# A change to a kernel

A Trainium2 kernel in raw Bass. Each change is traced through the code before it is run; then its result is given, and at the end why.

## The inputs

From the reference program:

~~~python
D_MODEL = 1024
BATCH = 1
SEQ = 256
DEPTH = 1
HEAD_DIM = 64
NSA_HEADS = 8
NSA_KV_GROUPS = 2
NSA_HPG = NSA_HEADS // NSA_KV_GROUPS
NSA_WIDTH = NSA_HEADS * HEAD_DIM
NSA_KV_COLS = NSA_KV_GROUPS * HEAD_DIM
FOX_HEADS = 8
FOX_WIDTH = FOX_HEADS * HEAD_DIM
CMP_BLOCK = 32
CMP_STRIDE = 16
CMP_HIDDEN = 256
SEL_BLOCK = 64
SEL_TOPN = 16
SEL_Q_BLOCK = 32
WINDOW = 512
Q_BLOCK = 128
N_EXPERTS = 32
TOP_K = 4
D_FF = D_MODEL
SWIGLU_LIMIT = 7.0
SWIGLU_ALPHA = 1.702
RMS_EPS = 1e-6
NEG_INF = -1e30
FORCED_SCORE = 1e9
S1 = NSA_WIDTH
S2 = S1 + 6 * NSA_KV_COLS
S3 = S2 + 3 * NSA_HEADS
S4 = S3 + 3 * FOX_WIDTH
S5 = S4 + FOX_HEADS
D_IN = S5 + 2 * D_MODEL
kernel_name = 'hybrid_nsa_fox_moe_block'
~~~

The reference program's inputs, by name, type and shape:

~~~text
x: float32 [1, 256, 1024]
g_attn: float32 [1, 1024]
w_in: float32 [1, 1024, 4896]
qn_nsa: float32 [1, 64]
kn_cmp: float32 [1, 64]
kn_sel: float32 [1, 64]
kn_win: float32 [1, 64]
pos_cmp_k: float32 [1, 32, 64]
w_ck1: float32 [1, 2048, 256]
b_ck1: float32 [1, 256]
w_ck2: float32 [1, 256, 64]
b_ck2: float32 [1, 64]
pos_cmp_v: float32 [1, 32, 64]
w_cv1: float32 [1, 2048, 256]
b_cv1: float32 [1, 256]
w_cv2: float32 [1, 256, 64]
b_cv2: float32 [1, 64]
b_nsa_gate: float32 [1, 24]
qn_fox: float32 [1, 64]
kn_fox: float32 [1, 64]
b_forget: float32 [1, 8]
w_up_nsa: float32 [1, 512, 1024]
w_up_fox: float32 [1, 512, 1024]
b_merge: float32 [1, 2048]
w_out: float32 [1, 1024, 1024]
g_mlp: float32 [1, 1024]
w_router: float32 [1, 1024, 32]
b_router: float32 [1, 32]
w_e_gate: float32 [1, 32, 1024, 1024]
b_e_gate: float32 [1, 32, 1024]
w_e_up: float32 [1, 32, 1024, 1024]
b_e_up: float32 [1, 32, 1024]
w_e_down: float32 [1, 32, 1024, 1024]
b_e_down: float32 [1, 32, 1024]
~~~

## The kernel

This version passes the check below. Parts that the changes do not touch are left out, as marked.

~~~python
from contextlib import ExitStack
import concourse.bass as bass
from concourse import mybir
ALU = mybir.AluOpType
ACT = mybir.ActivationFunctionType
F32 = mybir.dt.float32
F32R = mybir.dt.float32r
I32 = mybir.dt.int32
AX = mybir.AxisListType
P = 128
T = 256
NT = T // P
D = 1024
KD = D // P
# ... lines 15 to 19 left out
NC = 16
CMP_BLOCK, CMP_STRIDE = 32, 16
E = 32
C = 64
ROUNDS = T // C
TOPK = 4
# ... lines 26 to 32 left out
IN_HEADS = EX_SLOTS
STEPS = 4
# ... lines 35 to 41 left out
def build(nc, a, out):
    with ExitStack() as ctx:
        def sb(name, shape, dt=F32):
            return ctx.enter_context(nc.sbuf_tensor(name, shape, dt))
        def sem(name):
            return ctx.enter_context(nc.semaphore(name))
        banks = [ctx.enter_context(nc.psum_tensor(f"bank{i}", [P, 512], F32)) for i in range(4)]
        bank45 = ctx.enter_context(nc.psum_tensor("bank45", [P, 2, 512], F32))
        bank67 = ctx.enter_context(nc.psum_tensor("bank67", [P, 2, 512], F32))
        PJ = [banks[0], banks[1]]
        S = [banks[2], banks[3]]
        TB = [bank45[:, 0, :], bank45[:, 1, :]]
        OB = [bank67[:, 0, :], bank67[:, 1, :]]
        LAST_BANKS = [[OB, [banks[1], banks[2]]], [TB, [banks[3], banks[0]]]]
# ... lines 56 to 62 stand in the diff
            hT_hi, hT_lo = (parts.enter_context(nc.sbuf_tensor(n, [P, KD, T], F32R)) for n in ("hT_hi", "hT_lo"))
        ring = sb("ring", [P, EX_SLOTS, 4096])
        spare = sb("spare", [P, 2, 4096])
        x = sb("x", [P, NT, D])
        with ExitStack() as parts:
            oT_hi = parts.enter_context(nc.sbuf_tensor("oT_hi", [P, 4, 2, T], F32R))
        xn = sb("xn", [P, NT, D])
# ... lines 70 to 72 left out
        with ExitStack() as parts:
            parts.enter_context(nc.sbuf_tensor("expert_rows", [P, 1536], F32))
            bias_parts = parts.enter_context(nc.sbuf_tensor("bias_parts", [P, 2, 512], F32R))
        OT_PLACE = (0, 3, 1, 2)
        heads = sb("heads", [P, 7200])
        hT = heads[:, 4096:6144].rearrange("p (k t) -> p k t", t=T)
        e_bias = heads[:, 2048:3072].rearrange("p (m n) -> p m n", m=2)
        late = ring[:, 6, :]
        work = sb("work", [P, 2304])
# ... lines 82 to 85 left out
        w_r = sb("w_r", [P, KD, E])
        ident = sb("ident", [P, P])
        causal = sb("causal", [P, T])
        upto = sb("upto", [P, P])
        before = upto
        ones = sb("ones", [P, P])
# ... lines 92 to 94 left out
        slot_no = sb("slot_no", [P, C])
# ... lines 96 to 98 left out
        in_tile = sb("in_tile", [P, NT * E])
        round_off = sb("round_off", [P, ROUNDS])
        total_i = sb("total_i", [1, 3], I32)
        e_sel = sb("e_sel", [P, 2, 2 * C], F32R)
        sel_cols = sb("sel_cols", [P, 2, E])
        less_hi = sb("less_hi", [P, 1])
        gain_m = sb("gain_m", [P, KD])
# ... lines 106 to 131 left out
        ex_lead = [hflat_x[:, 512 * i:512 * i + 512].rearrange("p (k s) -> p k s", s=2 * C) for i in range(2)]
        ex_tail = hflat_x[:, 1024:1536].rearrange("p (k s) -> p k s", s=2 * C)
# ... lines 134 to 151 left out
        gate = sm_(48, "p (t n) -> p t n", t=NT)
# ... lines 153 to 158 left out
        above = sm_(64, "p (t e) -> p t e", t=NT)
        tot = sm_(8)
        b_router = sm_(E)
# ... lines 162 to 175 left out
        equal = work[:, 256:320].rearrange("p (t e) -> p t e", t=NT)
        count = work[:, 320:384].rearrange("p (t e) -> p t e", t=NT)
        chosen = work[:, 384:448].rearrange("p (t e) -> p t e", t=NT)
        comb = work[:, 448:512].rearrange("p (t e) -> p t e", t=NT)
        hot = work[:, 1536:1792].rearrange("p (t u s) -> p t u s", t=NT, u=2)
# ... lines 181 to 183 left out
        logits = work[:, 1472:1536].rearrange("p (t e) -> p t e", t=NT)
        x_in = [sem(f"x_in{t}") for t in range(NT)]
        vec_in, small_in, ebias_in, bdown_in, out_sent = map(sem, (
            "vec_in", "small_in", "ebias_in", "bdown_in", "out_sent"))
        gain_rows_in, kv_lead_in, w_c2_in, w_r_in = map(sem, ("gain_rows_in", "kv_lead_in", "w_c2_in", "w_r_in"))
        gain_turned, gain_kept = sem("gain_turned"), sem("gain_kept")
        ring_in = [sem(f"ring_in{i}") for i in range(EX_SLOTS)] + [sem("in_heads")]
        spare_in = [sem(f"spare_in{i}") for i in range(2)]
        vrow_set, pool_step, consts_made = map(sem, ("vrow_set", "pool_step", "consts_made"))
        mean_made, inv_made = sem("mean_made"), sem("inv_made")
        order_made = sem("order_made")
        v_step, a_step, v_loop_step = sem("vector_step"), sem("scalar_step"), sem("vector_loop_step")
        vec_turned, vec_kept = sem("vec_turned"), sem("vec_kept")
        xn_made, xn_turned, hT_made = sem("xn_made"), sem("xn_turned"), sem("hT_made")
        hT_hi_made, hT_lo_made = sem("hT_hi_made"), sem("hT_lo_made")
        hi_made, chunk_used = sem("hi_made"), sem("chunk_used")
        lo_made, lo_made_v = sem("low_made_by_gpsimd"), sem("low_made_by_vector")
        proj_done, proj_read_a, proj_read_v = sem("proj_done"), sem("proj_read_a"), sem("proj_read_v")
        gates_kept, gates_tanh, f_abs, f_exp, f_ln, f_neg = map(sem, (
            "gates_kept", "gates_tanh", "f_abs", "f_exp", "f_ln", "f_neg"))
        f_summed, f_placed = sem("f_summed"), sem("f_placed")
        kv_turned, blk_made, hid_done, hid_in, hid_tanh, hid_made, hid_rows, hid_turned = map(sem, (
            "kv_turned", "blk_made", "hid_done", "hid_in", "hid_tanh", "hid_made", "hid_rows", "hid_turned"))
        ck_done, ck_kept, ck_turned, ck_ready = map(sem, ("ck_done", "ck_kept", "ck_turned", "ck_ready"))
        turned, kept_a, kept_v = sem("turned"), sem("kept_a"), sem("kept_v")
        cs_done, cs_max, cs_exp, cp_made, cp_turned, cpT_made = map(sem, (
            "cs_done", "cs_max", "cs_exp", "cp_made", "cp_turned", "cpT_made"))
        s_done, s_max, p_made, p_scaled, p_turned, pT_made, o_done = map(sem, (
            "s_done", "s_max", "p_made", "p_scaled", "p_turned", "pT_made", "o_done"))
        merge_done, merge_made = sem("merge_done"), sem("merge_made")
        oT_hi_made, oT_lo_made, up_done, y_made, yT_hi_made, yT_lo_made, out_used, out_done = map(sem, (
            "oT_hi_made", "oT_lo_made", "up_done", "y_made", "yT_hi_made", "yT_lo_made", "out_used",
            "out_done"))
        squared, xn_ready, summed, lg_moved, lg_exp, comb_made = map(sem, ("squared", "xn_ready", "summed", "lg_moved", "lg_exp", "comb_made"))
        lg_done, sel_made, pos_done, route_made, comb_turned, combT_made = map(sem, (
            "lg_done", "sel_made", "pos_done", "route_made", "comb_turned", "combT_made"))
# ... lines 220 to 225 stand in the diff
        g_made, sig_made, up_read, eh_made, eh_turned, ehT_made = map(sem, (
            "g_made", "sig_made", "up_read", "eh_made", "eh_turned", "ehT_made"))
        y_kept, spread_done, added, rows_added = map(sem, (
            "y_kept", "spread_done", "added", "rows_added"))
        last_in = {m: sem(f"last_quarter_of_{m}_in") for m in ("up", "down")}
        last_down, last_spread, last_added = sem("last_down_half"), sem("last_spread"), sem("last_added")
        def gain_of(r):
            return vcol[:, r:r + 1]
        WIDE = [([q_tok[:, t, i] for t in range(NT)], qT[:, i, :], scaled[:, 16 + i:17 + i]) for i in range(4)] \
            + [([k[:, t] for t in range(NT)], kT, gain_of(row)) for k, kT, row in ((ks_tok, ksT, R_KS), (kw_tok, kwT, R_KW))]
        N_WIDE = len(WIDE)
        UNITS = [(fk_tok, fkT, 2 * i, gain_of(R_KF)) for i in range(4)] \
# ... lines 238 to 241 left out
        INVERTED = [rr[:, 0:1], rr[:, 1:2]] + [rrq[:, 0:G]] * 4 + [rrq] * 5 + [ck_r[0:NC, :], rrq] \
            + [rr[:, 0:1], rr[:, 1:2]]
# ... lines 244 to 268 left out
        for name, pieces, k, n in BLOCKS:
            s = slot_of[name]
            place = heads if s == IN_HEADS else ring[:, s, :]
# ... lines 272 to 276 left out
        MERGE, UP, OUT, N_PIECES = N_SPLIT, N_SPLIT + 16, N_SPLIT + 16 + KD, N_SPLIT + 16 + 2 * KD
# ... lines 278 to 297 left out
        def split_piece(j):
# ... lines 299 to 310 left out
            kk = j - OUT
# ... lines 312 to 323 left out
        def ex_place(m, h, u, first=False):
# ... lines 325 to 333 left out
        def col(ap, n):
            return ap.unsqueeze(2).to_broadcast([ap.shape[0], ap.shape[1], n])
        @block.sync
        def _(sp):
# ... lines 338 to 352 left out
            for r0, name in ((R_QN, "qn_nsa"), (R_KC, "kn_cmp"), (R_KS, "kn_sel"), (R_KW, "kn_win"),
                             (R_QF, "qn_fox"), (R_KF, "kn_fox")):
                n = G if r0 in (R_QN, R_KC, R_KS, R_KW) else 1
                sp.dma_start(vrow[r0:r0 + 1, 0:n * DH].rearrange("r (u d) -> r u d", u=n),
                             a[name].unsqueeze(1).to_broadcast([1, n, DH])).then_inc(vec_in, 16)
# ... lines 358 to 361 left out
            def load_late():
                sp.dma_start(w_c2[:, 0, :, :], a["w_ck2"][0].rearrange("(c p) n -> p c n", p=P)).then_inc(w_c2_in, 16)
                sp.dma_start(w_c2[:, 1, :, :], a["w_cv2"][0].rearrange("(c p) n -> p c n", p=P)).then_inc(w_c2_in, 16)
                sp.dma_start(w_r[:, :, :], a["w_router"][0].rearrange("(k p) n -> p k n", p=P)).then_inc(w_r_in, 16)
                sp.dma_start(gain_m[:, :].rearrange("p (h k) -> p h k", h=2),
                             a["g_mlp"][0].rearrange("(h p k) -> p h k", h=2, p=P)).then_inc(gain_in, 16)
# ... lines 368 to 378 left out
            def load_spares():
                for h in range(2):
                    sp.dma_start(spare[:, h, :], source("gate", h, E - STEPS)).then_inc(spare_in[h], 16)
# ... lines 382 to 387 left out
            def expert_body(base, u, last=False, ends=False):
# ... lines 389 to 397 left out
                for i, (m, h, back) in enumerate(BODY):
                    if last and m == "gate":
                        continue
                    place = ex_place(m, h, u - back)
                    first = isinstance(it, int) and it == 1
# ... lines 403 to 405 left out
                    elif first and (m, h) == ("up", 0):
                        sp.wait_ge(half_done["gate"], 1)
# ... lines 408 to 450 left out
            sp.wait_ge(half_done["gate"], total)
            load_quarters("down", E - 1, ex_place("down", 1, STEPS - 1))
            xo = x[:, :, :].rearrange("p t (h c n) -> p t h c n", h=2, c=2)
            for c in range(2):
                for t in range(NT):
                    sp.wait_ge(last_added, 2 * NT * c + 2 * t + 2)
                    dst = out[0, P * t:P * t + P, :].rearrange("p (h c n) -> p h c n", h=2, c=2)
                    sp.dma_start(dst[:, :, c, :], xo[:, t, :, c, :]).then_inc(out_sent, 16)
            sp.wait_ge(out_sent, 64)
        @block.gpsimd
        def _(pool):
            n = [0]
            def step(ins):
                n[0] += 1
                ins.then_inc(pool_step, 1)
                pool.wait_ge(pool_step, n[0])
# ... lines 467 to 494 left out
            def invert():
# ... lines 496 to 498 left out
                nc.gpsimd.tensor_tensor(r, r, minus_half[0:r.shape[0], 0:r.shape[1]], ALU.pow).then_inc(inv_made, 1)
# ... lines 500 to 529 left out
        def _(act):
            n = [0]
            def step(ins):
                n[0] += 1
                ins.then_inc(a_step, 1)
                act.wait_ge(a_step, n[0])
# ... lines 536 to 547 left out
            def keep_high_tile(t, j):
                act.wait_ge(hT_made, 2 * t + j + 1)
                k, q = slice(4 * j, 4 * j + 4), slice(P * t, P * t + P)
                nc.scalar.activation(hT_hi[:, k, q], hT[:, k, q], ACT.Copy).then_inc(hT_hi_made, 1)
# ... lines 552 to 567 left out
            def keep_unit_a(n):
                act.wait_ge(turned, n + 1)
                if n < N_WIDE:
                    _, dst, gain = WIDE[n]
                    ins = nc.scalar.activation(dst, TB[0][:, 0:T], ACT.Copy, scale=gain)
                else:
                    _, dst, h0, gain = UNITS[n - N_WIDE]
# ... lines 575 to 585 left out
            for i in range(12):
# ... lines 587 to 607 left out
                elif b == 1:
# ... lines 609 to 611 left out
                    if t == 1:
                        act.wait_ge(gates_kept, 2)
                        nc.scalar.activation(gate[:, :, :], gates[:, :, 0:24], ACT.Tanh, scale=0.5).then_inc(gates_tanh, 1)
# ... lines 615 to 667 left out
            for kk in range(4, KD):
                act.wait_ge(out_used, kk - 3)
# ... lines 670 to 676 left out
            for t in range(NT):
                act.wait_ge(inv_made, N_INV - NT + t + 1)
# ... lines 679 to 684 left out
            def keep_hot(done):
                act.wait_ge(hotw_turned, done)
                nc.scalar.activation(hotT, bank45[:, 1, 0:T].rearrange("p (t q) -> p t q", t=NT), ACT.Copy).then_inc(hotT_made, 1)
            def keep_y(done):
                act.wait_ge(mat_done["down"], done)
                nc.scalar.activation(e_y, banks[3][:, :], ACT.Copy).then_inc(y_kept, 1)
# ... lines 691 to 709 left out
        def _(dve):
            n = [0]
            def step(ins):
                n[0] += 1
                ins.then_inc(v_step, 1)
                dve.wait_ge(v_step, n[0])
            n_inv = [0]
            def row_mean(t):
                dve.wait_ge(squared, t + 1)
                nc.vector.tensor_scalar(rr[:, t:t + 1], ss[:, t:t + 1], 1.0 / D, EPS, ALU.mult, ALU.add).then_inc(mean_made, 1)
            def norm_row_tile(t):
                n_inv[0] += 1
                dve.wait_ge(inv_made, n_inv[0])
                nc.vector.tensor_scalar(xn[:, t, :], x[:, t, :], rr[:, t:t + 1], None, ALU.mult).then_inc(xn_made, 1)
            def keep_hT_tile(gain_col, bank_list, base, t, js=(0, 1)):
                for j in js:
                    dve.wait_ge(xn_turned, base + 2 * t + j + 1)
                    nc.vector.tensor_tensor(hT[:, 4 * j:4 * j + 4, P * t:P * t + P],
                                            bank_list[2 * t + j][:, :].rearrange("p (k q) -> p k q", k=4),
                                            col(vcol[:, gain_col + 4 * j:gain_col + 4 * j + 4], P), ALU.mult).then_inc(hT_made, 1)
# ... lines 730 to 733 left out
            nc.vector.tensor_copy(vcol[:, R_GA:R_GA + KD], TB[0][:, 0:KD]).then_inc(gain_kept, 1)
            dve.wait_ge(gain_kept, 1)
            keep_hT_tile(R_GA, [PJ[0], PJ[1], S[0], S[1]], 0, 0)
            def keep_low_tile(t, js=(0, 1)):
                q = slice(P * t, P * t + P)
                for j in js:
# ... lines 740 to 742 left out
                    nc.vector.tensor_tensor(hT_lo[:, ks, q], hT[:, ks, q], hT_hi[:, ks, q], ALU.subtract).then_inc(hT_lo_made, 1)
# ... lines 744 to 757 left out
            def head_mean(i, n_heads):
# ... lines 759 to 761 left out
                nc.vector.tensor_scalar(rrq[:, 0:n_heads], ssq[:, 0:n_heads], 1.0 / DH, EPS, ALU.mult, ALU.add).then_inc(mean_made, 1)
                n_inv[0] += 1
            def head_scale(i, c0, n_heads, dst):
                dve.wait_ge(inv_made, n_inv[0])
                nc.vector.tensor_tensor(dst, PROJ[i][:, c0:c0 + n_heads * DH].rearrange("p (h d) -> p h d", d=DH),
                                        col(rrq[:, 0:n_heads], DH), ALU.mult).then_inc(proj_read_v, 1)
# ... lines 768 to 777 left out
            def make_blocks(v):
                dve.wait_ge(kv_turned, v + 1)
                tb = TB[v].rearrange("p (g t) -> p g t", g=G)
                for par in range(2):
                    lo = 64 * par
                    for half in range(2):
# ... lines 784 to 787 left out
                        dst = blk[v][lo:lo + 64, 8 * half:8 * half + 8, :, 0:NC - 1].rearrange("p m g i -> p g i m")
# ... lines 789 to 804 left out
            def scale_q(t):
                dve.wait_ge(inv_made, n_inv[0])
# ... lines 807 to 817 left out
            nc.vector.tensor_copy(hid_a, S[0][:, 0:P]).then_inc(hid_rows, 1)
# ... lines 819 to 835 left out
            def keep_unit(n):
                dve.wait_ge(turned, n + 1)
                if n < N_WIDE:
                    _, dst, gain = WIDE[n]
                    ins = nc.vector.tensor_scalar(dst, TB[1][:, 0:T], gain, None, ALU.mult)
                else:
                    _, dst, h0, gain = UNITS[n - N_WIDE]
# ... lines 843 to 849 left out
            nc.vector.scalar_tensor_tensor(out=hflat, in0=hid_b, scalar=1.0, in1=hid_a, op0=ALU.add, op1=ALU.mult).then_inc(hid_made, 1)
            head_scale(7, 0, HF, fk_tok[:, 1, :, 0:DH])
            dve.wait_ge(f_summed, 1)
            nc.vector.tensor_tensor(before[:, :], upto[:, :], ident[:, :], ALU.subtract).then_inc(order_made, 1)
            nc.vector.tensor_copy(b_router, OB[0][:, 32:64])
            nc.vector.tensor_copy(fk_tok[:, :, :, DH], OB[0][:, 0:16].rearrange("p (t h) -> p t h", t=NT)).then_inc(f_placed, 1)
# ... lines 856 to 864 left out
            nc.vector.tensor_scalar(ck_r[0:NC, :], ck_ss[0:NC, :], 1.0 / DH, EPS, ALU.mult, ALU.add).then_inc(mean_made, 1)
# ... lines 866 to 868 left out
            dve.wait_ge(inv_made, n_inv[0] - 1)
            nc.vector.tensor_tensor(ck64.rearrange("p (g d) -> p g d", g=G), S[1][0:NC, 0:P].rearrange("p (g d) -> p g d", g=G),
                                    col(ck_r[0:NC, :], DH), ALU.mult)
            nc.vector.tensor_copy(vc16, S[1][0:NC, P:2 * P]).then_inc(ck_kept, 1)
# ... lines 873 to 894 left out
            nc.vector.tensor_tensor(c3, c3, col(csum, NC), ALU.subtract).then_inc(cs_max, 1)
# ... lines 896 to 905 left out
            nc.vector.tensor_tensor(c3, c3, col(csum, NC), ALU.mult).then_inc(cp_made, 1)
            keep_unit(9)
            dve.wait_ge(cp_turned, 1)
            nc.vector.tensor_copy(cpT, S[1][:, 0:T].rearrange("p (t q) -> p t q", t=NT)).then_inc(cpT_made, 1)
            keep_unit(11)
            keep_unit(13)
            def row_max(i, u):
# ... lines 913 to 919 left out
                nc.vector.tensor_tensor_reduce(sm[u][:, P:384], S[u][:, P:384], mask[:, :], scale, -NEG * 2,
                                               ALU.add, ALU.min, nmx[:, u, 1:2]).then_inc(s_max, 1)
            def keep_pT(m):
                dve.wait_ge(p_turned, m + 1)
                nc.vector.tensor_copy(prT[m % 2], TB[m % 2][:, 0:384]).then_inc(pT_made, 1)
# ... lines 925 to 962 left out
            for c in range(KD):
# ... lines 964 to 966 left out
                step(nc.vector.scalar_tensor_tensor(out=nsa, in0=mergeT[:, c, :], scalar=1.0, in1=nsa, op0=ALU.add, op1=ALU.mult))
                nc.vector.tensor_tensor(nsa, tmp_up, nsa, ALU.add).then_inc(y_made, 1)
# ... lines 969 to 973 left out
            step(nc.vector.tensor_reduce(sel_cols[:, :, :], ident[:, :].rearrange("p (h q e) -> p h e q", h=2, q=2), AX.X, ALU.add))
            step(nc.vector.tensor_reduce(less_hi[:, :], ident[:, :].rearrange("p (h q e) -> p h q e", h=2, q=2)[:, :, 1, :],
                                         AX.XY, ALU.add))
            step(nc.vector.tensor_scalar(less_hi[:, :], less_hi[:, :], -1.0, None, ALU.mult))
            for e in range(2):
                last = nc.vector.tensor_copy(e_sel[:, e, :].rearrange("p (h s) -> p h s", h=2),
                                             sel_cols[:, :, e:e + 1].to_broadcast([P, 2, C]))
                last.then_inc(sel_ready, 1)
# ... lines 982 to 984 left out
            for m in range(2):
                nc.vector.scalar_tensor_tensor(out=bias_parts[:, m, :], in0=bias_hi[:, m, :], scalar=less_hi[:, 0:1],
                                               in1=e_bias[:, m, :], op0=ALU.mult, op1=ALU.add).then_inc(bias_made, 1)
                dve.wait_ge(bias_made, m + 1)
            keep_low(dve, nc.vector, OUT + 6, lo_made_v)
            keep_low(dve, nc.vector, OUT + 7, lo_made_v)
            def add_out(t, h):
                return nc.vector.scalar_tensor_tensor(out=x[:, t, 512 * h:512 * h + 512], in0=(S, TB)[t][h][:, :], scalar=0.5,
                                                      in1=x[:, t, 512 * h:512 * h + 512], op0=ALU.mult, op1=ALU.add)
            def mean_of(t):
                nc.vector.tensor_scalar(rr[:, t:t + 1], ss[:, t:t + 1], 1.0 / D, EPS, ALU.mult, ALU.add).then_inc(mean_made, 1)
                n_inv[0] += 1
            dve.wait_ge(out_done, 1)
            add_out(0, 0)
            add_out(0, 1).then_inc(summed, 1)
            dve.wait_ge(last_half, 1)
            add_out(1, 0).then_inc(summed, 1)
            out_banks = [PJ[0], PJ[1], OB[0], OB[1]]
# ... lines 1003 to 1046 stand in the diff
            for t in range(NT):
                last = nc.vector.tensor_tensor(rt[:, :, :, t], above[:, t, :].unsqueeze(1).to_broadcast([P, ROUNDS, E]),
                                               col(round_off[:, :], E), ALU.add)
# ... lines 1050 to 1055 stand in the diff
            for r in range(2, ROUNDS):
                step(nc.vector.scalar_tensor_tensor(out=tot[:, 1:2], in0=tot[:, 0:1], scalar=float(C * r), in1=tot[:, 1:2],
                                                    op0=ALU.is_gt, op1=ALU.add))
            step(nc.vector.tensor_scalar(tot[:, 2:3], tot[:, 1:2], float(E), float(E), ALU.mult, ALU.add))
            nc.vector.tensor_scalar(tot[:, 3:4], tot[:, 2:3], -1.0, None, ALU.add)
            step(nc.vector.tensor_scalar(tot[:, 4:5], tot[:, 2:3], -float(E), None, ALU.add))
            nc.vector.tensor_copy(total_i[:, :], tot[0:1, 2:5]).then_inc(route_made, 1)
            def expert(it, u, first, ends=False):
                k = [0]
                def chain(ins):
                    k[0] += 1
                    ins.then_inc(v_loop_step, 1)
                    dve.wait_ge(v_loop_step, it * CHAIN + k[0])
                rv = route[:, :].rearrange("p (s j) -> p s j", j=4)
                rcols = rv[:, it:it + 4, :] if isinstance(it, int) else rv[:, bass.ds(it, 4), :]
# ... lines 1071 to 1077 stand in the diff
                        for i in range(2):
                            j = 4 * (2 + i) + t
                            last = nc.vector.tensor_scalar(hot[:, t, i, :], slot_no[:, :], now[:, j:j + 1], None, ALU.is_equal)
                        last.then_inc(hot_made, 1)
                if not first:
                    dve.wait_ge(hotw_turned, it)
                for t in range(NT):
                    last = nc.vector.tensor_scalar(hotw[:, t, :, :], slot_no[:, :].unsqueeze(1).to_broadcast([P, 2, C]),
                                                   now[:, t:t + 1], now[:, 2 + t:3 + t], ALU.is_equal, ALU.mult)
                last.then_inc(hotw_made, 1)
                if not first and not ends:
                    next_sel(it, u)
                dve.wait_ge(mat_done["gate"], it + 1)
                nc.vector.tensor_scalar(e_g, banks[1][:, :], LIMIT, None, ALU.min).then_inc(g_made, 1)
                if not first:
                    add_rows(it - 1, 2 if ends else 4)
                dve.wait_ge(mat_done["up"], it + 1)
                if ends:
                    dve.wait_ge(sig_made, it + 1)
                    for i in range(2):
                        rows_u, rows_g, rows_s, up = (w.rearrange("q (p k) -> q p k", k=4)[:, :, 2 * i:2 * i + 2]
                                                      for w in (e_u, e_g, e_sig, banks[2][:, :]))
                        step(nc.vector.tensor_scalar(rows_u, up, LIMIT, -LIMIT, ALU.min, ALU.max))
                        step(nc.vector.scalar_tensor_tensor(out=rows_u, in0=rows_u, scalar=1.0, in1=rows_g, op0=ALU.add, op1=ALU.mult))
# ... lines 1102 to 1104 left out
                nc.vector.tensor_scalar(e_u, banks[2][:, :], LIMIT, -LIMIT, ALU.min, ALU.max).then_inc(up_read, 1)
                dve.wait_ge(up_read, it + 1)
                dve.wait_ge(g_made, it + 1)
                chain(nc.vector.scalar_tensor_tensor(out=e_u, in0=e_u, scalar=1.0, in1=e_g, op0=ALU.add, op1=ALU.mult))
# ... lines 1109 to 1112 left out
            def keep_hT(done):
                dve.wait_ge(eh_turned, done)
                nc.vector.tensor_copy(e_hT, bank45[:, 0, :].rearrange("p (k h s) -> p k h s", h=2, s=C)).then_inc(ehT_made, 1)
            def next_sel(it, u):
                e1 = (it + 1) & (E - 1)
                sel = sel_cols[:, :, e1:e1 + 1] if isinstance(e1, int) else sel_cols[:, :, bass.ds(e1, 1)]
                dve.wait_ge(half_done["up"], it)
                nc.vector.tensor_copy(e_sel[:, (u + 1) % 2, :].rearrange("p (h s) -> p h s", h=2),
                                      sel.to_broadcast([P, 2, C])).then_inc(sel_ready, 1)
            def keep_x(i, u):
                if u % 2 == 0:
# ... lines 1124 to 1132 stand in the diff
                    t, h = j // 2, j % 2
                    dve.wait_ge(spread_done, i * 4 + j + 1)
# ... lines 1135 to 1142 stand in the diff
            dve.wait_ge(route_made, 1)
            total = dve.value_load(total_i[0:1, 0:1], min_val=E, max_val=ROUNDS * E)
            for u in range(1, STEPS):
                expert(u, u, False)
            more = dve.value_load(total_i[0:1, 2:3], min_val=0, max_val=ROUNDS * E - E)
            last_base = dve.snap(dve.to_reg(more + (E - STEPS)), min_val=E - STEPS, max_val=ROUNDS * E - STEPS)
            with dve.Fori(STEPS, last_base, STEPS) as base:
# ... lines 1150 to 1153 left out
            for i in range(2):
                dve.wait_ge(eh_turned, total + i)
                nc.vector.tensor_copy(e_hT[:, 2 * i:2 * i + 2], LAST_TURN[i][:, 256 * i:256 * i + 256].rearrange(
                    "p (k h s) -> p k h s", h=2, s=C)).then_inc(ehT_made, 1)
            add_rows(last_base + (STEPS - 2), 4, 2)
            for c in range(2):
                for t in range(NT):
                    for h in range(2):
                        dve.wait_ge(last_spread, 2 * NT * c + 2 * t + h + 1)
                        o = 512 * h + 256 * c
                        nc.vector.tensor_tensor(x[:, t, o:o + 256], x[:, t, o:o + 256], LAST_BANKS[c][t][h][:, 256 * c:256 * c + 256],
                                                ALU.add).then_inc(last_added, 1)
        @block.tensor
        def _(pe):
            mm = nc.tensor.matmul
            def turn_rows(src, t, bank_list):
                for j in range(2):
                    for k in range(4):
                        c = P * (4 * j + k)
                        last = nc.tensor.transpose(bank_list[2 * t + j][:, P * k:P * k + P], src[:, t, c:c + P], ident[:, :])
                    last.then_inc(xn_turned, 1)
            pe.wait_ge(consts_made, 1)
            for _ in range(10):
                mm(OB[0][:, 0:P], ident[:, :], ident[:, :], start=True, stop=True)
            pe.wait_ge(gain_rows_in, 16)
            nc.tensor.transpose(TB[0][:, 0:KD], vrow[0:KD, :], ident[0:KD, 0:KD]).then_inc(gain_turned, 1)
# ... lines 1180 to 1216 left out
            def turn_heads(n):
# ... lines 1218 to 1222 left out
                else:
                    src, dst, h0, gain = UNITS[n - N_WIDE]
# ... lines 1225 to 1249 left out
            nc.tensor.transpose(TB[0][:, 0:R_ALL], vrow[:, :], ident[0:R_ALL, 0:R_ALL]).then_inc(vec_turned, 1)
# ... lines 1251 to 1276 left out
            nc.tensor.transpose(S[0][:, P:2 * P], hid_a, ident[:, :]).then_inc(hid_turned, 1)
# ... lines 1278 to 1282 left out
            mm(OB[0][:, 8:16], upto[:, :], fb[:, 1, :], start=False, stop=True).then_inc(f_summed, 1)
# ... lines 1284 to 1305 left out
            mm(S[1][:, 0:P], spread[:, :], vc16, start=True, stop=True).then_inc(ck_turned, 1)
# ... lines 1307 to 1355 left out
            def scores(i):
                if i < 8:
# ... lines 1358 to 1362 left out
                    for u in range(2):
                        mm(S[u][:, P:384], qT[rows_of(u), i % 4, P:T], kT[rows_of(u), :], start=True, stop=True).then_inc(s_done, 1)
                    return
                for u in range(2):
# ... lines 1367 to 1369 left out
                    mm(S[u][:, P:384], fqT[:, h, P:T], fkT[:, h, :], start=True, stop=True).then_inc(s_done, 1)
# ... lines 1371 to 1438 left out
            def out_piece(kk, t, halves=(0, 1)):
                q, w = slice(P * t, P * t + P), quarter(OUT + kk)
                for h in halves:
                    ps = (S, TB)[t][h][:, :].rearrange("p (a b) -> p a b", b=P)
                    hs = slice(4 * h, 4 * h + 4)
                    mm(ps, yT_hi[:, kk, q], w_hi[:, hs, w], start=(kk == 0), stop=False)
                    mm(ps, yT_lo[:, kk, q], w_hi[:, hs, w], start=False, stop=False)
                    last = mm(ps, yT_hi[:, kk, q], w_lo[:, hs, w], start=False, stop=(kk == KD - 1))
                return last
            for kk in range(4):
                pe.wait_ge(yT_lo_made, kk + 1)
                if kk == 0:
                    pe.wait_ge(yT_lo_made, 4)
                pe.wait_ge(*low_done(OUT + kk + 1))
                out_piece(kk, 0)
                out_piece(kk, 1).then_inc(out_used, 1)
            pe.wait_ge(yT_lo_made, KD)
            for kk in range(4, KD):
                pe.wait_ge(*low_done(OUT + kk + 1))
                last = out_piece(kk, 0)
            last.then_inc(out_done, 1)
            for kk in range(4, KD):
                last = out_piece(kk, 1, (0,))
            last.then_inc(last_half, 1)
            def turn_sums(t, j):
                for k in range(4):
                    c = P * (4 * j + k)
                    last = nc.tensor.transpose(turned_banks[2 * t + j][:, P * k:P * k + P], x[:, t, c:c + P], ident[:, :])
                last.then_inc(xn_turned, 1)
            pe.wait_ge(summed, 1)
            turn_sums(0, 0)
            turn_sums(0, 1)
            for kk in range(4, KD):
                last = out_piece(kk, 1, (1,))
            last.then_inc(out_done, 1)
# ... lines 1474 to 1480 stand in the diff
            pe.wait_ge(w_r_in, 16)
            router(0, 0)
            pe.wait_ge(summed, 3)
            turn_sums(1, 1)
            router(0, 1).then_inc(lg_done, 1)
            router(1, 0)
            router(1, 1).then_inc(lg_done, 1)
# ... lines 1488 to 1501 stand in the diff
                for k in range(4):
                    c = P * (4 * half + k)
                    for t in range(NT):
                        last = mm(bank[:, P * k:P * k + P], xn[:, t, c:c + P], hot[:, t, :, :].rearrange("p u s -> p (u s)"),
                                  start=(t == 0), stop=(t == NT - 1))
                last.then_inc(gathered, 1)
            def product(m, h, bank, lhs, it, base, u, first=False, in_last=False):
                place = ex_place(m, h, u, first)
                if in_last and place in LEFT_OUT:
                    pe.wait_ge(spare_in[h], 16)
                    w = spare[:, h, :].rearrange("p (k n) -> p k n", k=4)
                else:
# ... lines 1514 to 1524 stand in the diff
                        last = mm(bank[C * half:C * half + C, :], lhs(kk), w[:, k, 512 * half:512 * half + 512],
                                  start=(kk == 0 and m == "down"), stop=(kk == KD - 1))
                last.then_inc((half_done, mat_done)[h][m], 1)
            def scatter(i, t, biases=False):
                if biases and t == 0:
                    pe.wait_ge(combT_made, 1)
                    pe.wait_ge(bdown_in, 16)
                if t == 0:
                    pe.wait_ge(y_kept, i + 1)
                    pe.wait_ge(hotT_made, i + 1)
                    if not (isinstance(i, int) and i == 0):
                        pe.wait_ge(rows_added, i * 2)
                for h in range(2):
                    if t == 1:
                        pe.wait_ge(added, i * 2 + h + 1)
                    if biases:
                        mm(bank67[:, h, :], combT[:, t, :], b_down[:, 512 * h:512 * h + 512], start=True, stop=False)
                    mm(bank67[:, h, :], hotT[C * h:C * h + C, t, :], e_y[C * h:C * h + C, :], start=not biases, stop=True).then_inc(spread_done, 1)
            def x_of(u):
                c = C * (u % 2)
                return lambda kk: (ex_lead[(u // 2) % 2][:, kk, c:c + C] if kk < 4 else ex_tail[:, kk - 4, c:c + C])
            def h_of(kk):
                return e_hT[:, kk % 4, kk // 4, :]
            def turn_hot(done):
                pe.wait_ge(hotw_made, done)
                for t in range(NT):
                    last = nc.tensor.transpose(bank45[:, 1, P * t:P * t + P], hotw[:, t, :, :].rearrange("p u s -> p (u s)"), ident[:, :])
                last.then_inc(hotw_turned, 1)
            def turn_h(done):
                pe.wait_ge(eh_made, done)
                for k in range(4):
                    last = nc.tensor.transpose(bank45[:, 0, P * k:P * k + P], e_h[:, P * k:P * k + P], ident[:, :])
# ... lines 1557 to 1567 stand in the diff
                    gather(None, 1, False)
                elif u % 2 and not (in_last and u == STEPS - 1):
                    gather(it + 3, 0, True)
                if not first:
                    turn_hot(it)
# ... lines 1573 to 1580 stand in the diff
                product("up", 0, banks[2], x_of(u), it, base, u, first, in_last)
                ends = in_last and u == STEPS - 1
                if not first and not ends:
                    scatter(it - 1, 1, isinstance(it, int) and it == 3)
# ... lines 1585 to 1598 stand in the diff
            last_step = pe.value_load(total_i[0:1, 1:2], min_val=E - 1, max_val=ROUNDS * E - 1)
            for u in range(1, STEPS):
                expert(0, u)
            more = pe.value_load(total_i[0:1, 2:3], min_val=0, max_val=ROUNDS * E - E)
            last_base = pe.snap(pe.to_reg(more + (E - STEPS)), min_val=E - STEPS, max_val=ROUNDS * E - STEPS)
            with pe.Fori(STEPS, last_base, STEPS) as base:
                for u in range(STEPS):
# ... lines 1606 to 1609 left out
            keep_warm(2, banks[1])
            for i in range(2):
                pe.wait_ge(eh_made, total + i)
                for k in range(2 * i, 2 * i + 2):
                    last = nc.tensor.transpose(LAST_TURN[i][:, P * k:P * k + P], e_h[:, P * k:P * k + P], ident[:, :])
# ... lines 1615 to 1618 left out
            for h in range(2):
                place = ex_place("down", h, STEPS - 1)
                s, nth = EX_ORDER[place % EX_SLOTS], place // EX_SLOTS + 1 - left_out(place)
                w_last.append((s, n_in[s] + 16 * nth + last_base * (16 * fills // STEPS)))
            def last_product(h, k, c):
                w = ring[:, w_last[h][0], :].rearrange("p (k n) -> p k n", k=4)
                for half in range(2):
                    o = 512 * half + 256 * c
                    last = mm(LAST_DOWN[c][C * half:C * half + C, 256 * c:256 * c + 256], h_of(4 * h + k), w[:, k, o:o + 256],
# ... lines 1628 to 1639 left out
            pe.wait_ge(last_in["down"], 16)
# ... lines 1641 to 1670 left out
~~~

## The check

Each version is built for the chip and then run in the instruction-level simulator with its race detector on. The run must end, and the outputs must be finite and agree with the reference within bounds. A version can fail by a data race, a semaphore race, a deadlock, NaN or inf, wrong values, a read of memory that it has not written, or a refusal by the build. The simulator fills memory that was never written with NaN and refuses most reads of bytes that still belong to an earlier tile. The race detector takes semaphore waits and drains, with what follows from them, as order. Queue order serves between TensorE's matmuls and transposes, except in the row-tile case below; on another engine it does not order a compute instruction's write after an earlier compute instruction's read, whatever the distance. It also counts as data races, when nothing orders them, two engines on one PSUM bank and 32-partition quadrant, reads included; two matmuls from different row tiles of one tiling mode into one bank and quadrant; and two Pool instructions in which different Q7 cores both read or both write the same 16 partitions, the cores being counted from each operand's start partition. A wait on an engine's compute instruction covers its earlier compute instructions. Most reads of SBUF or PSUM bytes last written under another tensor's name are refused, padding included.

## Change 1, to the kernel above

~~~diff
--- before.py
+++ after.py
@@ -56,7 +56,8 @@
         LAST_DOWN = [banks[3], banks[0]]
         PROJ = [bank67[:, 0, :], bank67[:, 1, :], banks[2], banks[3]] + [banks[0], banks[1]] * 4
         LIFT = [banks[0], banks[1], banks[2], banks[3], bank67[:, 0, :], bank67[:, 1, :], banks[0], banks[1]]
-        FIRST_LEAD = banks[2]
+        FIRST_BANKS = [banks[2], banks[0], bank67[:, 0, :], bank45[:, 0, :]]
+        LOGITS = [banks[0], banks[2]]
         LAST_TURN = [TB[0], banks[2]]
         with ExitStack() as parts:
             w_hi, w_lo = (parts.enter_context(nc.sbuf_tensor(n, [P, KD, 512], F32R)) for n in ("w_hi", "w_lo"))
@@ -220,6 +221,7 @@
         hot_made, gathered, ex_made = sem("hot_made"), sem("gathered"), sem("ex_made")
         bias_hi_made, bias_made, sel_ready, gain_in = map(sem, ("bias_hi_made", "bias_made", "sel_ready", "gain_in"))
         last_half, load_counted = sem("last_out_half"), sem("load_counted")
+        first_gathered, first_rows = sem("first_rows_gathered"), sem("first_rows_made")
         hotw_made, hotw_turned, hotT_made = sem("hotw_made"), sem("hotw_turned"), sem("hotT_made")
         half_done = {m: sem(f"expert_{m}_half_done") for m in ("gate", "up", "down")}
         mat_done = {m: sem(f"expert_{m}_done") for m in ("gate", "up", "down")}
@@ -1003,44 +1005,55 @@
             keep_hT_tile(R_GM, out_banks, 4, 0)
             dve.wait_ge(squared, NT + 1)
             mean_of(0)
+            inverted_0 = n_inv[0]
             dve.wait_ge(out_done, 2)
             add_out(1, 1).then_inc(summed, 1)
             keep_hT_tile(R_GM, out_banks, 4, 1)
             dve.wait_ge(squared, NT + 2)
             mean_of(1)
+            def choose(t):
+                dve.wait_ge(lg_done, t + 1)
+                step(nc.vector.scalar_tensor_tensor(out=logits[:, t, :], in0=LOGITS[t][:, 0:E], scalar=rr[:, t:t + 1],
+                                                    in1=b_router, op0=ALU.mult, op1=ALU.add))
+                step(nc.vector.max(top8[:, t, :], logits[:, t, :]))
+                fourth = top8[:, t, TOPK - 1:TOPK].to_broadcast([P, E])
+                nc.vector.tensor_tensor(equal[:, t, :], logits[:, t, :], fourth, ALU.is_equal)
+                step(nc.vector.tensor_tensor(above[:, t, :], logits[:, t, :], fourth, ALU.is_gt))
+                step(nc.vector.tensor_reduce(tot[:, t:t + 1], above[:, t, :], AX.X, ALU.add))
+                step(nc.vector.tensor_tensor_scan(count[:, t, :], in_tile[:, 0:E], equal[:, t, :], tot[:, t:t + 1], ALU.mult, ALU.add))
+                step(nc.vector.scalar_tensor_tensor(out=count[:, t, :], in0=count[:, t, :], scalar=float(TOPK), in1=equal[:, t, :],
+                                                    op0=ALU.is_le, op1=ALU.mult))
+                nc.vector.tensor_tensor(chosen[:, t, :], above[:, t, :], count[:, t, :], ALU.add).then_inc(sel_made, 1)
+            def place(t):
+                dve.wait_ge(pos_done, t + 1)
+                step(nc.vector.scalar_tensor_tensor(out=above[:, t, :], in0=TB[t][:, 0:E], scalar=1.0, in1=chosen[:, t, :],
+                                                    op0=ALU.add, op1=ALU.mult))
+                nc.vector.scalar_tensor_tensor(out=hot[:, t, :, :], in0=slot_no[:, :].unsqueeze(1).to_broadcast([P, 2, C]), scalar=1.0,
+                                               in1=above[:, t, 0:2].unsqueeze(2).to_broadcast([P, 2, C]),
+                                               op0=ALU.add, op1=ALU.is_equal).then_inc(hot_made, 1)
+            def keep_first(half):
+                for i in range(2):
+                    dve.wait_ge(first_gathered, 2 * half + i + 1)
+                    c = 4 * half + 2 * i
+                    nc.vector.tensor_tensor((ex_lead[0], ex_tail)[half][:, 2 * i:2 * i + 2, :],
+                                            FIRST_BANKS[2 * half + i][:, 0:2 * P].rearrange("p (k s) -> p k s", k=2),
+                                            col(gain_m[:, c:c + 2], 2 * C), ALU.mult).then_inc(first_rows, 1)
+            dve.wait_ge(inv_made, inverted_0)
+            choose(0)
             dve.wait_ge(inv_made, n_inv[0])
-            dve.wait_ge(lg_done, 2)
-            for t in range(NT):
-                last = nc.vector.scalar_tensor_tensor(out=logits[:, t, :], in0=PJ[0][:, E * t:E * t + E], scalar=rr[:, t:t + 1],
-                                                      in1=b_router, op0=ALU.mult, op1=ALU.add)
-            step(last)
-            for t in range(NT):
-                last = nc.vector.max(top8[:, t, :], logits[:, t, :])
-            step(last)
-            fourth = top8[:, :, TOPK - 1:TOPK].to_broadcast([P, NT, E])
-            nc.vector.tensor_tensor(equal, logits, fourth, ALU.is_equal)
-            step(nc.vector.tensor_tensor(above[:, :, :], logits, fourth, ALU.is_gt))
+            choose(1)
+            dve.wait_ge(sel_made, 2)
+            place(0)
+            place(1)
             nc.vector.tensor_tensor(lg[:, :, :], logits, top8[:, :, 0:1].to_broadcast([P, NT, E]), ALU.subtract).then_inc(lg_moved, 1)
-            step(nc.vector.tensor_reduce(tot[:, 0:2], above[:, :, :], AX.X, ALU.add))
-            nc.vector.tensor_scalar(tot[:, 2:4], tot[:, 0:2], -1.0, float(TOPK), ALU.mult, ALU.add)
-            step(nc.vector.tensor_tensor_scan(work[:, 320:384], in_tile[:, :], work[:, 256:320], 0.0, ALU.mult, ALU.add))
-            step(nc.vector.tensor_tensor(count, count, col(tot[:, 2:4], E), ALU.is_le))
-            step(nc.vector.tensor_tensor(count, count, equal, ALU.mult))
-            nc.vector.tensor_tensor(chosen, above[:, :, :], count, ALU.add).then_inc(sel_made, 1)
-            dve.wait_ge(sel_made, 1)
+            dve.wait_ge(gain_in, 16)
+            keep_first(0)
             dve.wait_ge(lg_exp, 1)
             step(nc.vector.tensor_tensor(comb, lg[:, :, :], chosen, ALU.mult))
             step(nc.vector.tensor_reduce(tot[:, 4:6], comb, AX.X, ALU.add))
             step(nc.vector.reciprocal(tot[:, 6:8], tot[:, 4:6]))
             nc.vector.tensor_tensor(comb, comb, col(tot[:, 6:8], E), ALU.mult).then_inc(comb_made, 1)
             dve.wait_ge(comb_made, 1)
-            dve.wait_ge(pos_done, 1)
-            step(nc.vector.scalar_tensor_tensor(out=above[:, :, :], in0=TB[1][:, 0:NT * E].rearrange("p (t e) -> p t e", t=NT),
-                                                scalar=1.0, in1=chosen, op0=ALU.add, op1=ALU.mult))
-            for t in range(NT):
-                nc.vector.scalar_tensor_tensor(out=hot[:, t, :, :], in0=slot_no[:, :].unsqueeze(1).to_broadcast([P, 2, C]), scalar=1.0,
-                                               in1=above[:, t, 0:2].unsqueeze(2).to_broadcast([P, 2, C]),
-                                               op0=ALU.add, op1=ALU.is_equal).then_inc(hot_made, 1)
             steps = ROUNDS * E
             nc.vector.memset(route[:, steps * 4:], 0.0)
             rt = route[:, 0:steps * 4].rearrange("p (r e j) -> p r e j", r=ROUNDS, e=E)
@@ -1050,6 +1063,7 @@
             for t in range(NT):
                 last = nc.vector.tensor_copy(rt[:, :, :, 2 + t], comb[:, t, :].unsqueeze(1).to_broadcast([P, ROUNDS, E]))
             step(last)
+            keep_first(1)
             dve.wait_ge(load_counted, 1)
             step(nc.vector.tensor_reduce(tot[:, 0:1], S[1][:, 0:E], AX.X, ALU.max))
             step(nc.vector.tensor_scalar(tot[:, 1:2], tot[:, 0:1], float(C), None, ALU.is_gt))
@@ -1071,7 +1085,7 @@
                 chain(nc.vector.tensor_copy(now.rearrange("p (s j) -> p s j", j=4), rcols))
                 if not first:
                     keep_hT(it)
-                if not ends:
+                if not first and not ends:
                     keep_x(it, u)
                 if u % 2 == 0:
                     for t in range(NT):
@@ -1124,9 +1138,8 @@
                     dst, c = ex_tail, 4
                 else:
                     dst, c = ex_lead[((u + 1) // 2) % 2], 0
-                dve.wait_ge(gathered, i + 2)
-                bank = FIRST_LEAD if isinstance(i, int) and i < 0 else banks[0]
-                nc.vector.tensor_tensor(dst, bank[:, :].rearrange("p (k s) -> p k s", s=2 * C),
+                dve.wait_ge(gathered, i)
+                nc.vector.tensor_tensor(dst, banks[0][:, :].rearrange("p (k s) -> p k s", s=2 * C),
                                         col(gain_m[:, c:c + 4], 2 * C), ALU.mult).then_inc(ex_made, 1)
             def add_rows(i, end=4, first=0):
                 for j in range(first, end):
@@ -1135,8 +1148,6 @@
                     ins = nc.vector.tensor_tensor(x[:, t, 512 * h:512 * h + 512], x[:, t, 512 * h:512 * h + 512],
                                                   bank67[:, j % 2, :], ALU.add)
                     ins.then_inc(added if t == 0 else rows_added, 1)
-            dve.wait_ge(gain_in, 16)
-            keep_x(-1, -1)
             dve.wait_ge(comb_turned, 1)
             nc.vector.tensor_copy(combT, OB[1][0:E, 0:T].rearrange("p (t q) -> p t q", t=NT)).then_inc(combT_made, 1)
             expert(0, 0, True)
@@ -1474,7 +1485,7 @@
             def router(t, j):
                 pe.wait_ge(hT_made, 4 + 2 * t + j + 1 if t else 6)
                 for k in range(4 * j, 4 * j + 4):
-                    last = mm(PJ[0][:, E * t:E * t + E], hT[:, k, P * t:P * t + P], w_r[:, k, :], start=(k == 0), stop=(k == KD - 1))
+                    last = mm(LOGITS[t][:, 0:E], hT[:, k, P * t:P * t + P], w_r[:, k, :], start=(k == 0), stop=(k == KD - 1))
                 return last
             pe.wait_ge(summed, 2)
             turn_sums(1, 0)
@@ -1488,14 +1499,29 @@
             def keep_warm(n, bank=S[0]):
                 for _ in range(n):
                     mm(bank[:, 0:P], ident[:, :], ones[:, :], start=True, stop=True)
-            keep_warm(11)
+            def first_bias():
+                pe.wait_ge(bias_made, 2)
+                pe.wait_ge(sel_ready, 1)
+                mm(banks[1][:, :], e_sel[:, 0, :], bias_parts[:, 0, :], start=True, stop=False)
             pe.wait_ge(sel_made, 1)
             pe.wait_ge(order_made, 1)
-            mm(TB[1][:, 0:E], before[:, :], chosen[:, 0, :], start=True, stop=True)
-            mm(TB[1][:, E:2 * E], ones[:, :], chosen[:, 0, :], start=True, stop=False)
-            mm(TB[1][:, E:2 * E], before[:, :], chosen[:, 1, :], start=False, stop=True).then_inc(pos_done, 1)
+            mm(TB[0][:, 0:E], before[:, :], chosen[:, 0, :], start=True, stop=True).then_inc(pos_done, 1)
+            mm(TB[1][:, 0:E], ones[:, :], chosen[:, 0, :], start=True, stop=False)
             mm(S[1][:, 0:E], ones[:, :], chosen[:, 0, :], start=True, stop=False)
-            mm(S[1][:, 0:E], ones[:, :], chosen[:, 1, :], start=False, stop=True).then_inc(load_counted, 1)
+            first_bias()
+            keep_warm(2, OB[0])
+            pe.wait_ge(sel_made, 2)
+            mm(TB[1][:, 0:E], before[:, :], chosen[:, 1, :], start=False, stop=True).then_inc(pos_done, 1)
+            def gather_first(half):
+                for t in range(NT):
+                    if half == 0:
+                        pe.wait_ge(hot_made, t + 1)
+                    for k in range(4):
+                        c = P * (4 * half + k)
+                        last = mm(FIRST_BANKS[2 * half + k // 2][:, P * (k % 2):P * (k % 2) + P], xn[:, t, c:c + P],
+                                  hot[:, t, :, :].rearrange("p u s -> p (u s)"), start=(t == 0 and k % 2 == 0), stop=(t == NT - 1 and k % 2 == 1))
+                        if t == NT - 1 and k % 2 == 1:
+                            last.then_inc(first_gathered, 1)
             def gather(n, half, newest, bank=banks[0]):
                 if newest:
                     pe.wait_ge(hot_made, n)
@@ -1514,11 +1540,13 @@
                     s, nth = EX_ORDER[place % EX_SLOTS], place // EX_SLOTS + 1 - (left_out(place) if in_last else 0)
                     pe.wait_ge(ring_in[s], n_in[s] + 16 * nth + base * (16 * fills // STEPS))
                     w = ring[:, s, :].rearrange("p (k n) -> p k n", k=4)
-                if h == 0 and m != "down":
+                if h == 0 and m != "down" and not (first and m == "gate"):
                     pe.wait_ge(sel_ready, it + 1)
                     mm(bank[:, :], e_sel[:, u % 2, :], bias_parts[:, (m == "up") * 1, :], start=True, stop=False)
                 for k in range(4):
                     kk = 4 * h + k
+                    if first and m == "gate":
+                        pe.wait_ge(first_rows, kk // 2 + 1)
                     if in_last and u == STEPS - 1 and (m, kk) == ("up", 6):
                         pe.wait_ge(last_in["up"], 16)
                     for half in range(2):
@@ -1557,11 +1585,14 @@
                 last.then_inc(eh_turned, 1)
             def expert(base, u, first=False, in_last=False):
                 it = base + u
-                if u % 2 == 0:
-                    pe.wait_ge(ex_made, it + 1)
+                if u % 2 == 0 and not first:
+                    pe.wait_ge(ex_made, it - 1)
                 if not first:
                     pe.wait_ge(g_made, it)
                 product("gate", 0, banks[1], x_of(u), it, base, u, first, in_last)
+                if first:
+                    gather_first(1)
+                    turn_weights()
                 if not first:
                     turn_h(it)
                 if u % 2 == 0 and not first:
@@ -1573,8 +1604,8 @@
                     pe.wait_ge(ehT_made, it)
                     product("down", 0, banks[3], h_of, it - 1, base, u - 1, False, in_last)
                     product("down", 1, banks[3], h_of, it - 1, base, u - 1, False, in_last)
-                if u % 2 == 0:
-                    pe.wait_ge(ex_made, it + 2)
+                if u % 2 == 0 and not first:
+                    pe.wait_ge(ex_made, it)
                 product("gate", 1, banks[1], x_of(u), it, base, u, first, in_last)
                 if not first:
                     scatter(it - 1, 0, isinstance(it, int) and it == 3)
@@ -1585,14 +1616,14 @@
                 product("up", 1, banks[2], x_of(u), it, base, u, first, in_last)
                 if ends:
                     scatter(it - 1, 1)
+            def turn_weights():
+                mm(S[1][:, 0:E], ones[:, :], chosen[:, 1, :], start=False, stop=True).then_inc(load_counted, 1)
+                pe.wait_ge(comb_made, 1)
+                for t in range(NT):
+                    last = nc.tensor.transpose(OB[1][0:E, P * t:P * t + P], comb[:, t, :], ident[:, :])
+                last.then_inc(comb_turned, 1)
             pe.wait_ge(xn_ready, 1)
-            pe.wait_ge(comb_made, 1)
-            for t in range(NT):
-                last = nc.tensor.transpose(OB[1][0:E, P * t:P * t + P], comb[:, t, :], ident[:, :])
-            last.then_inc(comb_turned, 1)
-            gather(2, 0, True, FIRST_LEAD)
-            gather(None, 1, False)
-            pe.wait_ge(bias_made, 2)
+            gather_first(0)
             expert(0, 0, True)
             pe.wait_ge(route_made, 1)
             total = pe.value_load(total_i[0:1, 0:1], min_val=E, max_val=ROUNDS * E)
~~~

### Trace

1. Hunks, in order.
 - `FIRST_LEAD` goes. `FIRST_BANKS` (banks[2], banks[0], bank67 half 0, bank45 half 0) and `LOGITS` (banks[0], banks[2]) arrive.
 - Two semaphores, `first_gathered` and `first_rows`, are added.
 - VectorE: routing is split per tile into `choose` and `place`, and `keep_first` arrives. `sel_made` and `pos_done` now count to 2, and the scan starts from `tot[:, t:t+1]`.
 - `keep_first(1)` goes before the load count. `keep_x` is skipped in expert 0 and waits `gathered, i`.
 - TensorE: router banks, `first_bias`, two warm matmuls in OB[0], `gather_first`; `product` waits on `first_rows`; the `ex_made` waits drop by 2; `turn_weights` moves inside expert 0.

2. Router. Does `mm(LOGITS[t][:, 0:E], ...)` hit a bank in use? LOGITS[0]=PJ[0] was read by `keep_hT_tile` for tile 0, and the router waits `hT_made` 6. LOGITS[1]=banks[2]=S[0] was read by `add_out(0, 0)`, and the queue has passed `pe.wait_ge(summed, 1)`. `choose(0)` reads banks[0] after `lg_done` 1, while TensorE may be writing only banks[2]. The separate banks are what make the earlier read legal.

3. `choose(0)` runs after `inverted_0`, taken right after `mean_of(0)`. The last two entries of `INVERTED` are rr column 0 then column 1, so column 0 is ready. Pool may still be raising column 1, which is other bytes.

4. Chain inside `choose`. Each dependent result passes through `step`; `equal` is followed by a stepped `above`, and a wait covers earlier instructions of the engine. `chosen` is last and increments `sel_made`. Only one PSUM tensor input appears, which VectorE allows. The scan's initial value is a [P,1] SBUF operand.

5. Does the scan still choose four? It computes `in_tile * state + equal`. The writer of `in_tile` is left out. If column 0 is 1, the count starts at the number above, and `count <= 4` equals the old `count <= 4 - above`. If column 0 is 0, the start is lost, but a row without ties has one equal element with count 1, which also passes. The two differ only when logits tie at the fourth place. For untied rows both readings give the same choice.

6. Positions. TB[0] takes `before` times chosen 0 (`pos_done` 1). TB[1] takes `ones` times chosen 0 with start, then, after `sel_made` 2, `before` times chosen 1 without start (`pos_done` 2). Between them come S[1], banks[1] and OB[0], so no other `first_mm` clears TB[1]'s bits; the Trainium skill's PSUM page confines the clear to the bank written. The sums match the old ones. TB[0], TB[1] and S[1] were last read by `add_out`, closed by `pe.wait_ge(summed, 3)`.

7. `first_bias` starts banks[1]. Its last reader was `keep_hT_tile` tile 0, j=1 (`hT_made` 6). `sel_ready` 1 covers e_sel slot 0, and `bias_made` 2 is waited here. `product` skips its own bias for `first and m == "gate"` and has start False, so it adds to the bias. The warm matmuls use OB[0], read by `hT_made` 7, which the router waited for. Nothing else writes banks[1] in between.

8. `place(t)`. The rewrite of `above` follows `sel_made` 2, so the earlier read for `chosen` is over. `hot` is written after a stepped `above`. `lg_moved` now comes after `hot`; logits are work 1472:1536 and hot is 1536:1792, so they are disjoint. The declaration of `lg` is left out.

9. `gather_first(0)` by hand.
 - t=0 waits `hot_made` 1. k=0 writes banks[2] columns 0:128 with start; k=1 writes 128:256 without start, where the bits were just cleared, so it overwrites. k=2 and 3 do the same in banks[0].
 - t=1 waits `hot_made` 2 and accumulates; increments come at k=1 and k=3.
 - On hardware a missing stop on even k matters little, since `last_mm` has no effect there.
 - Both logits banks were read before: `place(0)` follows `choose(1)`.

10. `keep_first(0)` reads banks[2] at count 1 while TensorE may write banks[0], and banks[0] at count 2. It fills ex_lead[0] chunks 0:2 and 2:4 with gains 0:2 and 2:4. Gate waits `kk // 2 + 1`: 1,1,2,2, then 3,3,4,4. The old `keep_x(-1, -1)` also filled ex_lead[0], and `x_of(0)` reads it. Whatever else shares `hflat_x` is left out.

11. `gather_first(1)`: bank67 half 0 had only the warm matmuls. bank45 half 0 is TB[0], read by `place(0)`, and `hot_made` 2 covers that. Later writers: `scatter(0, 0)` in bank67 and `turn_h(1)` in bank45 come after gate half 1, which waited for `first_rows` 4. The up bias in banks[2] and the gather at it=1 in banks[0] come after `first_rows` 2.

12. Deadlock? TensorE: gather 0, gate half 0 (needs `keep_first(0)`), gather 1, S[1] matmul, wait `comb_made`, transposes, gate half 1. VectorE: `lg_moved`, `keep_first(0)`, `lg_exp`, comb, route rows, `keep_first(1)`, load count, wait `comb_turned`. Each wait is met by something earlier in the other queue: `comb_made` needs only gather 0, `keep_first(1)` needs gather 1, and gate half 1 needs `first_rows` 4, issued before the load count. `xn_ready` belongs to left-out lines, but `lg_moved` is sent before VectorE waits on gathers, so either ScalarE order can proceed.

13. Is `hot` overwritten early in expert 0? The two tile increments there rewrite it after `keep_first(1)` waited `first_gathered` 4, the last matmul reading it. That chain also orders the write after the first write. `hot_made` reaches 4, which `gather(it + 3, ...)` at it=1 expects.

14. Shifted counts. it=1: gather half 0 makes `gathered` 1; `keep_x(1, 1)` waits 1 and makes `ex_made` 1. it=2: TensorE waits 1, gathers half 1 (`gathered` 2); `keep_x(2, 2)` waits 2 and makes 2; gate half 1 waits 2. it=3: gathering into banks[0] follows that. it=4: waits 3, supplied by `keep_x(3, 3)`. Every old value fell by exactly the two first gathers. On the last trip `ends` skips both sides as before.

15. S[1]: start with chosen 0, then chosen 1 in `turn_weights`; nothing writes banks[3] in between. The reduce waits `load_counted`, and the first down product comes after TensorE's `route_made` wait. OB[1] takes the transposes; its reader of tile 1, j=1 ended at `hT_made` 8. `turn_weights` is defined before the first call of `expert`. VectorE's local name `place` replaces no printed use there.

16. Weighing. No fault was found. The riskiest new access is bank45 half 0 in `gather_first(1)`, which follows `place(0)` reading TB[0]; `pe.wait_ge(hot_made, t + 1)` in half 0 closes it. What remains uncertain is unseen: sharing of `hflat_x`, and any left-out user of the changed counters. The forecast is that the version passes.

Verdict before the run: it passes the check (chance of passing: 84 in 100).

### Result

The version passed the check. It also gave the right result on a Trainium2 chip.

## Why change 1 passed

A near version failed with a data race:

~~~text
PsumBankConflict: PSUM bank conflict (core 0): DVE READ(bank0) and the earlier PE WRITE(bank0) both use PSUM bank 0, partitions 0-31, and nothing orders them: the earlier instruction is PE instruction #1353 and engine DVE is only synchronized with PE instructions through #1345.
Prior Instruction I-4427 :  PE Matmult out=[dt.float32@bank0_set+32:[[512, 128], [1, 32]]] in=[dt.float32@w_r_set+224:[[256, 128], [1, 32]], dt.float32@heads_set+6016:[[7200, 128], [1, 128]]] start_tensor_calc=False stop_tensor_calc=True tile_size=(128, 128) tile_position=(0, 0)  update:S[lg_done]++1
[cut]
~~~

From that version to this one (the hunks that bear on the fault; one other is left out):

~~~diff
--- before.py
+++ after.py
@@ -57,5 +57,6 @@
         PROJ = [bank67[:, 0, :], bank67[:, 1, :], banks[2], banks[3]] + [banks[0], banks[1]] * 4
         LIFT = [banks[0], banks[1], banks[2], banks[3], bank67[:, 0, :], bank67[:, 1, :], banks[0], banks[1]]
-        FIRST_LEAD = banks[2]
+        FIRST_BANKS = [banks[2], banks[0], bank67[:, 0, :], bank45[:, 0, :]]
+        LOGITS = [banks[0], banks[2]]
         LAST_TURN = [TB[0], banks[2]]
         with ExitStack() as parts:
@@ -1013,5 +1014,5 @@
             def choose(t):
                 dve.wait_ge(lg_done, t + 1)
-                step(nc.vector.scalar_tensor_tensor(out=logits[:, t, :], in0=PJ[0][:, E * t:E * t + E], scalar=rr[:, t:t + 1],
+                step(nc.vector.scalar_tensor_tensor(out=logits[:, t, :], in0=LOGITS[t][:, 0:E], scalar=rr[:, t:t + 1],
                                                     in1=b_router, op0=ALU.mult, op1=ALU.add))
                 step(nc.vector.max(top8[:, t, :], logits[:, t, :]))
@@ -1032,9 +1033,10 @@
                                                op0=ALU.add, op1=ALU.is_equal).then_inc(hot_made, 1)
             def keep_first(half):
-                dst, bank = (ex_lead[0], ex_tail)[half], (FIRST_LEAD, banks[0])[half]
-                for k in range(4):
-                    dve.wait_ge(first_gathered, 4 * half + k + 1)
-                    nc.vector.tensor_tensor(dst[:, k:k + 1, :], bank[:, P * k:P * k + P].rearrange("p (k s) -> p k s", k=1),
-                                            col(gain_m[:, 4 * half + k:4 * half + k + 1], 2 * C), ALU.mult).then_inc(first_rows, 1)
+                for i in range(2):
+                    dve.wait_ge(first_gathered, 2 * half + i + 1)
+                    c = 4 * half + 2 * i
+                    nc.vector.tensor_tensor((ex_lead[0], ex_tail)[half][:, 2 * i:2 * i + 2, :],
+                                            FIRST_BANKS[2 * half + i][:, 0:2 * P].rearrange("p (k s) -> p k s", k=2),
+                                            col(gain_m[:, c:c + 2], 2 * C), ALU.mult).then_inc(first_rows, 1)
             dve.wait_ge(inv_made, inverted_0)
             choose(0)
@@ -1484,5 +1486,5 @@
                 pe.wait_ge(hT_made, 4 + 2 * t + j + 1 if t else 6)
                 for k in range(4 * j, 4 * j + 4):
-                    last = mm(PJ[0][:, E * t:E * t + E], hT[:, k, P * t:P * t + P], w_r[:, k, :], start=(k == 0), stop=(k == KD - 1))
+                    last = mm(LOGITS[t][:, 0:E], hT[:, k, P * t:P * t + P], w_r[:, k, :], start=(k == 0), stop=(k == KD - 1))
                 return last
             pe.wait_ge(summed, 2)
@@ -1508,9 +1510,8 @@
             mm(S[1][:, 0:E], ones[:, :], chosen[:, 0, :], start=True, stop=False)
             first_bias()
-            keep_warm(2)
+            keep_warm(2, OB[0])
             pe.wait_ge(sel_made, 2)
             mm(TB[1][:, 0:E], before[:, :], chosen[:, 1, :], start=False, stop=True).then_inc(pos_done, 1)
             def gather_first(half):
-                bank = (FIRST_LEAD, banks[0])[half]
                 for t in range(NT):
                     if half == 0:
@@ -1518,7 +1519,7 @@
                     for k in range(4):
                         c = P * (4 * half + k)
-                        last = mm(bank[:, P * k:P * k + P], xn[:, t, c:c + P], hot[:, t, :, :].rearrange("p u s -> p (u s)"),
-                                  start=(t == 0 and k == 0), stop=(t == NT - 1))
-                        if t == NT - 1:
+                        last = mm(FIRST_BANKS[2 * half + k // 2][:, P * (k % 2):P * (k % 2) + P], xn[:, t, c:c + P],
+                                  hot[:, t, :, :].rearrange("p u s -> p (u s)"), start=(t == 0 and k % 2 == 0), stop=(t == NT - 1 and k % 2 == 1))
+                        if t == NT - 1 and k % 2 == 1:
                             last.then_inc(first_gathered, 1)
             def gather(n, half, newest, bank=banks[0]):
~~~

`choose(0)` is meant to read tile 0's logits while TensorE still computes tile 1's. That is legal only because `LOGITS = [banks[0], banks[2]]` gives each tile its own PSUM bank.

The near version kept both tiles in `PJ[0]`. Its message names a matmul that writes bank 0 at column offset 32, reads `w_r_set` and updates `lg_done`. That is the last matmul of `router(1, 1)`. The DVE read is not printed; likely it is `choose(0)` after `lg_done` 1. DVE was synchronized only through PE #1345, and #1353 is eight later, which matches the four matmuls each of `router(1, 0)` and `router(1, 1)`.

The columns were disjoint, but the bank and partitions 0-31 were shared. The message states this rule, and the Trainium skill's PSUM page agrees: guard by bank and quadrant, not by address.

Tile 1's logits in banks[2] also require `keep_warm(2, OB[0])`; the default bank S[0] is banks[2], so the warm matmuls could overwrite them before `choose(1)` reads them (not run).

The near `keep_first` likewise read one column block while TensorE could write the next block of the same bank (likely a second conflict, not run). `FIRST_BANKS[2 * half + i]` now gives each pair of blocks its own bank.

The trace in hindsight. The forecast was right. Step 2 decided it, saying the separate banks "make the earlier read legal"; steps 9 and 10 did the same for the gathers. Step 16 ranked bank45 as riskiest, whereas the near run broke at the logits.

False: step 11, "bank67 half 0 had only the warm matmuls": `out_banks` includes OB[0], read for tile 1 at `hT_made` 7, as step 7 itself says. Step 12's "`comb_made` needs only gather 0" holds for what it needs from TensorE's queue; `dve.wait_ge(lg_exp, 1)`, which that step's own list names, precedes it too.

Steps 5, 8, 10 and 12 rested on left-out lines: the writer of `in_tile`, the place of `lg`, sharers of `hflat_x`, and `xn_ready`. The pass settles these for the checked inputs, but not rows tied at the fourth logit.

To carry over. When a change lets VectorE start on one tile's PSUM result while TensorE still computes the next, check that the two lie in different banks or quadrants, since disjoint columns of one bank still conflict; then check every other writer, such as warm-up matmuls, of the bank newly used.
